# A change to a kernel

A Trainium2 kernel in raw Bass for eight cores. Each change is traced through the code before it is run; then its result is given, and at the end why.

## The inputs

From the reference program:

~~~python
D_MODEL = 1024
BATCH = 32
SEQ = 256
DEPTH = 1
DEC_BATCH = 2
DEC_SEQ = 1024
GRID_W = 64
D_A = 512
N_HEADS_A = 4
HEAD_A = D_A // N_HEADS_A
N_DIRS = 2
D_B = 512
N_POOL_GROUPS = 4
POOL_GROUP = D_B // N_POOL_GROUPS
POOL_WINDOWS = (2, 4, 8, 16)
D_FF = -(-8 * D_MODEL // (3 * 256)) * 256
CHUNK = 32
EPS = 1e-6
SPLITS = [D_A, 2 * D_A, 3 * D_A, 4 * D_A, 5 * D_A, 5 * D_A + D_B, 5 * D_A + D_B + D_MODEL]
IN_COLS = 5 * D_A + D_B + 2 * D_MODEL
def setup_inputs(seed: int = 0) -> dict:
    key = jax.random.key(seed)
    ks = jax.random.split(key, 20)
    nrm = lambda k, shape, scale: jax.random.normal(k, shape, jnp.float32) * scale
    return {
        'x_prompt': nrm(ks[0], (BATCH, SEQ, D_MODEL), 1.0),
        'x_sample': nrm(ks[1], (DEC_BATCH, DEC_SEQ, D_MODEL), 1.0),
        'state_hgrn': nrm(ks[2], (DEC_BATCH, DEPTH, N_DIRS, N_HEADS_A, HEAD_A, HEAD_A), 0.5),
        'c': nrm(ks[3], (DEC_BATCH, D_MODEL), 1.0),
        'c_ctx': nrm(ks[4], (D_MODEL,), 1.0),
        'w_ada': nrm(ks[5], (DEPTH, D_MODEL, 6 * D_MODEL), D_MODEL ** -0.5),
        'b_ada': nrm(ks[6], (DEPTH, 6 * D_MODEL), 0.02),
        'norm1_g': 1.0 + nrm(ks[7], (DEPTH, D_MODEL), 0.05),
        'w_in': nrm(ks[8], (DEPTH, D_MODEL, IN_COLS), D_MODEL ** -0.5),
        'hgrn_lb_logits': nrm(ks[9], (DEPTH + 1, N_DIRS, D_A), 0.5),
        'hgrn_norm_g': 1.0 + nrm(ks[10], (DEPTH, D_A), 0.05),
        'w_branch_a': nrm(ks[11], (DEPTH, D_A, D_MODEL), D_A ** -0.5),
        'pool_w': nrm(ks[12], (DEPTH, N_POOL_GROUPS, POOL_GROUP, POOL_GROUP), POOL_GROUP ** -0.5),
        'pool_scale': 1.0 + nrm(ks[13], (DEPTH, D_B), 0.05),
        'w_branch_b': nrm(ks[14], (DEPTH, D_B, D_MODEL), D_B ** -0.5),
        'w_out': nrm(ks[15], (DEPTH, D_MODEL, D_MODEL), D_MODEL ** -0.5),
        'norm2_g': 1.0 + nrm(ks[16], (DEPTH, D_MODEL), 0.05),
        'w_ffn_in': nrm(ks[17], (DEPTH, D_MODEL, 2 * D_FF), D_MODEL ** -0.5),
        'w_ffn_out': nrm(ks[18], (DEPTH, D_FF, D_MODEL), D_FF ** -0.5),
        'final_g': 1.0 + nrm(ks[19], (D_MODEL,), 0.05),
    }
~~~

## The kernel

This version passes the check below. Parts that the changes do not touch are left out, as marked.

~~~python
import collections
import numpy as np
import ml_dtypes
import concourse.bass as bass
import concourse.mybir as mybir
from concourse.bass_utils import run_bass_kernel_spmd
F32 = mybir.dt.float32
BF16 = mybir.dt.bfloat16
U16 = mybir.dt.uint16
AF = mybir.ActivationFunctionType
ALU = mybir.AluOpType
AX = mybir.AxisListType
D = 1024
KC = 8
T = 1280
NT = 10
D_A = 512
D_FF = 2816
FC = 22
IN_COLS = 5120
EPS = 1e-6
CH = 128
HALF = 64
TGS = [(0, 512, 0), (512, 512, 0), (1024, 256, 1)]
N_CORES = 8
SLOT = 4096
def _pool_consts():
    wins = (2, 4, 8, 16)
    p1 = np.zeros((4, 256, 256), np.float32)
# ... lines 30 to 39 left out
    p2 = np.zeros((4, 1024, 1024), np.float32)
# ... lines 41 to 55 left out
    p1, _, p2, _ = _pool_consts()
# ... lines 57 to 70 left out
    return spans, offs, total
SPANS, POOL_B, POOL_COLS = _pool_tiles()
POOL_LOADS = ((0, 2), (2, 3), (3, 4))
POOL_A = [SPANS[g][0][2] for g in (0, 0, 2, 3)]
POOL_N = [1, 1, 2, 3]
POOL_W = [POOL_B[g1 - 1] + 512 - POOL_A[g0] for g0, g1 in POOL_LOADS]
def _scan_consts():
    s = np.arange(128)[:, None]
    t = np.arange(128)[None, :]
    mf = np.tile((s <= t).astype(np.uint16), (1, 4))
    mb = np.tile((s >= t).astype(np.uint16), (1, 4))
    rmask = np.ones((128, T), np.float32)
    rmask[:, ::CH] = 0.0
    return mf, mb, rmask
def _colT(v, n):
    return np.ascontiguousarray(np.asarray(v, np.float32).reshape(n, 128).T)
def tg_of(i):
    return 0 if i < 4 else (1 if i < 8 else 2)
def plan():
    order = []
# ... lines 91 to 93 left out
    order += [("gs", 0, 0), ("gs", 0, 1), ("v", 0), ("v", 1), ("v", 2), ("ge", 0, 0), ("v", 3), ("v", 4), ("v", 5), ("ge", 0, 1),
              ("v", 6), ("v", 7), ("v", 8), ("v", 9), ("zog", 0), ("zog", 1), ("tr", 0, 0, 0), ("tr", 0, 0, 1)]
    order += [("sc", 0, tg, 0) for tg in range(3)]
    order += [("zog", 2), ("tr", 0, 1, 0), ("tr", 0, 1, 1)]
    order += [("sc", 0, tg, 1) for tg in range(3)]
    order += [("zog", 3), ("ada", 4)]
    zp = [("zp", i) for i in range(NT)]
    p1 = [[("p1", g, tg) for tg in range(3)] for g in range(4)]
    p2 = [[("p2", g, tg) for tg in range(3)] for g in range(4)]
    for hh in range(3):
        nx = hh + 1
        on = [[("on", hh - 1, tg)] if hh >= 1 else [] for tg in range(3)]
        order += [("u", hh, 0, 0), ("u", hh, 0, 1), ("st", hh, 0)] + on[1] + [("pf", nx, 0)]
        if hh == 2:
            order.append(("ada", 5))
        order += [("u", hh, 1, 0), ("u", hh, 1, 1), ("st", hh, 1)] + on[2] + [("pf", nx, 1)]
        order += [("u", hh, 2, 0), ("u", hh, 2, 1), ("st", hh, 2), ("pf", nx, 2)]
        order += [("gl", nx), ("end", hh)] + [("pq", nx, tg) for tg in range(3)]
        order += [("gs", nx, 0), ("gs", nx, 1), ("po", hh, 0), ("po", hh, 1), ("ge", nx, 0), ("po", hh, 2), ("nm", hh, 0)]
        order += zp[3 * hh:3 * hh + 2] + [("ge", nx, 1), zp[3 * hh + 2], ("nm", hh, 1)]
        if hh == 2:
            order.append(("ada", 6))
        order += [("tr", nx, 0, 0), ("tr", nx, 0, 1)] + [("sc", nx, tg, 0) for tg in range(3)]
        order += [("tr", nx, 1, 0), ("tr", nx, 1, 1)] + [("sc", nx, tg, 1) for tg in range(3)]
        order += [("on", hh, 0), ("nm", hh, 2)]
    order += [zp[9], ("u", 3, 0, 0), ("u", 3, 0, 1), ("st", 3, 0), ("on", 2, 1), ("mg", 0, 0), ("u", 3, 1, 0), ("u", 3, 1, 1),
              ("st", 3, 1), ("on", 2, 2)] + p1[0] + [("u", 3, 2, 0), ("u", 3, 2, 1), ("st", 3, 2)] + p2[0] + p1[1]
    order += [("mg", 0, 1)] + p2[1] + [("ada", 7), ("mg", 0, 2), ("ada", 8), ("end", 3), ("po", 3, 0), ("po", 3, 1), ("nm", 3, 0),
                                      ("po", 3, 2), ("nm", 3, 1), ("on", 3, 0)] + p1[2]
    order += [("nm", 3, 2), ("on", 3, 1), ("on", 3, 2), ("mg", 1, 0)] + p2[2] + [("mg", 1, 1)] + p1[3]
    order += [("mg", 1, 2)] + p2[3] + [("ada", 9)]
    for n_ in range(8):
        for tg in range(3):
            if n_ >= 2:
                order.append(("mg", n_, tg))
            order.append(("mb", n_, tg))
        if n_ in (4, 6):
            order.append(("ada", 8 + n_ // 2))
    for tg in range(3):
        wo = [("wo", n2, tg) for n2 in range(8)]
# ... lines 134 to 140 left out
    for tg in range(3):
# ... lines 142 to 148 left out
PSUM_OF = {"ada": 1, "rms": 1, "rb": 1, "v": 1, "zp": 1, "zog": 3, "pf": 2, "pq": 1, "tr": 1, "sc": 1, "u": 1, "po": 1,
           "nm": 1, "p1": 1, "p2": 1, "mg": 2, "mb": 2, "wo": 1, "ff": 2, "fo": 1}
POOL_OF = {"rb": "r", "wo": "l", "ff": "l", "fo": "l", "u": "u", "pf": "g", "pq": "g", "tr": "u", "sc": "u", "po": "o", "nm": "u", "zp": "g", "p1": "g", "p2": "g"}
PSUM_POOL = lambda it: "g" if (it[0] == "ada" and 4 <= it[1] < 10) or (it[0] == "mg" and it[1] < 2) else POOL_OF.get(it[0], "all")
BANKS = {"u": (0, 1), "g": (2, 3, 4), "o": (5, 6, 7), "all": tuple(range(8)), "l": tuple(range(7)), "r": (7,)}
GRP = ((0, 1, 2, 3), (4, 5, 6, 7), (8, 9))
def psum_plan(order):
    turn = collections.Counter()
    full, held, tiles = 0, {}, {}
    for it in order:
        for sub in range(PSUM_OF.get(it[0], 0)):
            pool = PSUM_POOL(it)
            b = BANKS[pool][turn[pool] % len(BANKS[pool])]
            turn[pool] += 1
            full += 1
            tiles[(it, sub)] = (b, full, held.get(b))
            held[b] = (it, sub)
    return tiles
def rank_of(order):
    seen, rank = collections.Counter(), {}
    for it in order:
        seen[it[0]] += 1
        rank[it] = seen[it[0]]
    return rank
ORDER = plan()
TILES = psum_plan(ORDER)
N = rank_of(ORDER)
def build_nc():
    from contextlib import ExitStack
    nc = bass.Bass("TRN2", target_bir_lowering=False)
    def din(name, shape, dt=F32):
        return nc.dram_tensor(name, list(shape), dt, kind="ExternalInput").ap()
    x_d = din("x", [128, KC, T])
    cT_d = din("cT", [128, 16])
    s0_d = din("s0", [128, 4, 2, 128])
    fneg_d = din("fneg", [128, 2, NT])
    poolM_d = din("poolM", [128, POOL_COLS], BF16)
    invc_d = din("invc", [4, T])
    mf_d = din("mf", [128, 512], U16)
    mb_d = din("mb", [128, 512], U16)
    rmask_d = din("rmask", [128, T], BF16)
    idb_d = din("idb", [128, 128], BF16)
    w_ada_d = din("w_ada", [12, 128, KC * 512])
    b_adaT_d = din("b_adaT", [128, 48])
    n1gT_d = din("n1gT", [128, 8])
    n2gT_d = din("n2gT", [128, 8])
    fgT_d = din("fgT", [128, 8])
    w_v_d = din("w_v", [128, KC * 512])
    w_head_d = din("w_head", [4, 128, 3 * KC * 128])
# ... lines 198 to 208 left out
    y_d = nc.dram_tensor("y", [128, KC, T], F32, kind="ExternalOutput").ap()
    st_d = nc.dram_tensor("st", [5, 2, 4, 128, 128], F32, kind="ExternalOutput").ap()
    stack = ExitStack()
    with stack:
        ARENA = 212800
        arena = nc.alloc_sbuf_tensor("arena", [128, ARENA // 4], F32)
        base = nc.lookup_mloc(arena).addr
        off = [0]
        def at(name, shape, dt, where):
            return nc.alloc_sbuf_tensor_at(name, list(shape), dt, offset=base + where)
        def alloc(name, shape, dt):
            nbytes = int(np.prod(shape[1:])) * (4 if dt == F32 else 2)
            where = off[0]
            off[0] += (nbytes + 31) // 32 * 32
            assert off[0] <= ARENA, (name, off[0])
            return at(name, shape, dt, where)
        xT = alloc("xT", [128, KC, T], F32)
        sct = at("sct", [128, 2, T], BF16, 0)
        sbf = at("sbf", [128, 2, NT, 128], BF16, 5120)
        ring2 = at("ring2", [128, SLOT], BF16, 10240)
        pstr = at("pstr", [128, max(POOL_W)], BF16, 18432)
        pmT = at("pmT", [128, T], BF16, 18432 + 2 * max(POOL_W))
        invb = at("invb", [128, T], F32, 18432 + 2 * max(POOL_W) + 2 * T)
        assert 18432 + 2 * max(POOL_W) + 6 * T <= off[0]
        hT = alloc("hT", [128, KC, T], BF16)
        ring = alloc("ring", [128, 2, SLOT], BF16)
        identb = alloc("identb", [128, 128], BF16)
        onesb = alloc("onesb", [128, 128], BF16)
        mfm = alloc("mfm", [128, 512], U16)
        mbm = alloc("mbm", [128, 512], U16)
        cT = alloc("cT", [128, 16], F32)
        scT = alloc("scT", [128, 2, 8], BF16)
        badaT = alloc("badaT", [128, 48], F32)
        modT = alloc("modT", [128, 48, 2], F32)
        g1c = alloc("g1c", [128, 8], F32)
        g2c = alloc("g2c", [128, 8], F32)
        fgc = alloc("fgc", [128, 8], F32)
        G1 = alloc("G1", [128, 8, 2], F32)
        G2 = alloc("G2", [128, 8, 2], F32)
# ... lines 248 to 271 left out
        qT = alloc("qT", [128, 2, 2, T], BF16)
        kT = alloc("kT", [128, 2, T], BF16)
# ... lines 274 to 299 left out
        banks = [nc.alloc_psum_tensor("ps%d" % i, [128, 512], F32) for i in range(8)]
        def sem(name):
            return stack.enter_context(nc.semaphore(name))
# ... lines 303 to 305 left out
        d_st, d_y = [sem("d_st0"), sem("d_st1")], sem("d_y")
        t_full, t_sq = sem("t_full"), sem("t_sq")
        a_lb, a_lno, a_sc, a_sq, a_rs, a_h, a_v, a_zp = [
            sem("a_" + s) for s in ("lb", "lno", "sc", "sq", "rs", "h", "v", "zp")]
        a_zog, a_q, a_sg, a_lf, a_cs, a_ex, a_kt = [
            sem("a_" + s) for s in ("zog", "q", "sg", "lf", "cs", "ex", "kt")]
        a_s2, a_osq, a_ors, a_ob, a_gate, a_ff = [sem("a_" + s) for s in ("s2", "osq", "ors", "ob", "gate", "ff")]
        v_set, v_lbd, v_om, v_mod, v_G, v_nt, v_v = [
            sem("v_" + s) for s in ("set", "lbd", "om", "mod", "G", "nt", "v")]
        v_ti, v_bb, v_kd, v_qq, v_kt, v_S = [sem("v_" + s) for s in ("ti", "bb", "kd", "qq", "kt", "S")]
        v_sc, v_on, v_oa, v_pm, v_m, v_mg, v_act, v_res, v_fin = [
            sem("v_" + s) for s in ("sc", "on", "oa", "pm", "m", "mg", "act", "res", "fin")]
        p_z, p_sb, p_end = [sem("p_" + s) for s in ("z", "sb", "end")]
        p_lm, p_h1, p_mc = [sem("p_" + s) for s in ("lm", "h1", "mc")]
        def full(it, sub):
            return TILES[(it, sub)][1]
        def ps_of(it, sub):
            return banks[TILES[(it, sub)][0]]
        def freed(it, sub):
            kind, n = it[0], N[it]
            if kind == "v":
# ... lines 327 to 341 left out
        wblocks, wb_of, wslot, wturn, wprev = [], {}, [], [], []
        in_slot = [[] for _ in range(10)]
        def add_block(key, src, slot):
            k = len(wblocks)
            wb_of[key] = k
            wblocks.append(src)
            wslot.append(slot)
            wprev.append(in_slot[slot][-1] if in_slot[slot] else None)
            in_slot[slot].append(k)
            wturn.append(len(in_slot[slot]))
        for b in range(4):
            add_block(("ada", b), w_ada_d[b], b % 2)
        add_block(("h", 0), w_head_d[0], 0)
        add_block("v", w_v_d, 1)
        add_block("zog", w_zog_d, 2)
        add_block(("h", 1), w_head_d[1], 0)
        add_block(("ada", 4), w_ada_d[4], 1)
        add_block("zp", w_zp_d, 1)
        add_block(("h", 2), w_head_d[2], 2)
        add_block(("h", 3), w_head_d[3], 0)
        for b in range(5, 8):
            add_block(("ada", b), w_ada_d[b], 2)
        add_block(("ada", 8), w_ada_d[8], 1)
        add_block(("ada", 9), w_ada_d[9], 3)
        add_block(("m", 0), w_mrg_d[0], 0)
        add_block(("m", 1), w_mrg_d[1], 1)
        add_block(("m", 2), w_mrg_d[2], 3)
        late = [(("m", 3), w_mrg_d[3]), (("m", 4), w_mrg_d[4]), (("ada", 10), w_ada_d[10]), (("m", 5), w_mrg_d[5]),
                (("m", 6), w_mrg_d[6]), (("ada", 11), w_ada_d[11]), (("m", 7), w_mrg_d[7])]
        late += [(("o", b), wout_d[b]) for b in range(2)]
        late += [(("f", b), wffin_d[b]) for b in range(11)] + [(("fo", b), wffout_d[b]) for b in (6, 7)]
        for b in range(6):
# ... lines 374 to 376 left out
        WKEY = {"ada": lambda it: ("ada", it[1]), "v": lambda it: "v", "zp": lambda it: "zp",
                "zog": lambda it: "zog", "pf": lambda it: ("h", it[1]), "pq": lambda it: ("h", it[1]), "mg": lambda it: ("m", it[1]), "mb": lambda it: ("m", it[1]),
                "wo": lambda it: ("o", it[1] // 4), "ff": lambda it: ("f", it[1] // 2), "fo": lambda it: ("fo", it[1])}
        begins, ends, through = {}, {}, {}
        for it in ORDER:
# ... lines 382 to 386 left out
        BEGINS = {it: k for k, it in begins.items()}
        NEXT_IN = {wprev[k]: k for k in range(len(wblocks)) if wprev[k] is not None}
        LOAD_AFTER = {it: NEXT_IN[k] for k, it in ends.items() if k in NEXT_IN}
        def wtile(k, o, shp):
            n_el = int(np.prod(shp))
            return slots[wslot[k]][:, o:o + n_el].rearrange("p (a b) -> p a b", a=shp[0])
# ... lines 393 to 395 left out
        N_SMALL = 16 * (len(small) + 1)
        def v_s_of(hh, dr, c):
            p = c if dr == 0 else NT - 1 - c
            return 20 * hh + 2 * p + dr + 1
        @block.tensor
        def _(pe):
            def bank_for(it, sub):
                b, _, before = TILES[(it, sub)]
                if before is not None:
                    s, v = freed(*before)
                    pe.wait_ge(s, v)
                return banks[b]
            def feat(pt, w, tg):
                t0, n, g = TGS[tg]
                for kc in range(KC):
                    ins = pe.matmul(pt[:, 0:n], w[:, kc, :], hT[:, kc, t0:t0 + n], start=kc == 0, stop=kc == KC - 1)
                ins.then_inc(t_full, 1)
            for it in ORDER:
# ... lines 414 to 475 left out
                elif kind == "tr":
# ... lines 477 to 479 left out
                    pe.wait_ge(v_set, 1)
                    pe.wait_ge(v_kd, 2 * hh + dr + 1)
                    for i in tiles:
                        o = (i - 8 * part) * 128
                        ins = pe.transpose(ptb[:, o:o + 128], kT[:, dr, i * 128:(i + 1) * 128], identb[:])
                    ins.then_inc(t_full, 1)
                elif kind == "sc":
                    _, hh, tg, dr = it
                    t0, n, g = TGS[tg]
                    pt = bank_for(it, 0)
                    pe.wait_ge(v_kd, 2 * hh + dr + 1)
                    pe.wait_ge(v_qq, 2 * hh + dr + 1)
                    for i in range(t0 // 128, (t0 + n) // 128):
                        o, m = i * 128 - t0, i * 128 + HALF
                        near, far = (slice(m - HALF, m), slice(m, m + HALF)) if dr == 0 else (
                            slice(m, m + HALF), slice(m - HALF, m))
                        on, of = near.start - i * 128, far.start - i * 128
                        pe.matmul(pt[:, o + of:o + of + HALF], kT[:, dr, i * 128:(i + 1) * 128],
                                  qT[:, hh % 2, dr, far], start=True, stop=True)
                        ins = pe.matmul(pt[on:on + HALF, o + on:o + on + HALF], kT[:, dr, near],
                                        qT[:, hh % 2, dr, near], start=True, stop=True)
                    ins.then_inc(t_full, 1)
                elif kind == "u":
                    _, hh, g_, dr = it
                    pt = bank_for(it, 0)
                    pe.wait_ge(v_kt if dr == 0 else a_kt, 2 * (hh + 1))
                    pe.wait_ge(v_v, 5)
                    pe.wait_ge(a_v, 5)
                    for q, p in enumerate(GRP[g_]):
                        c = p if dr == 0 else NT - 1 - p
# ... lines 510 to 512 left out
                elif kind == "po":
# ... lines 514 to 516 left out
                    pe.wait_ge(p_sb, 18 * (hh + 1))
                    pe.wait_ge(v_sc, 6 * (hh + 1))
                    for i in range(t0 // 128, (t0 + n) // 128):
                        c = slice(i * 128, (i + 1) * 128)
# ... lines 521 to 529 left out
                elif kind == "nm":
# ... lines 531 to 533 left out
                    pe.wait_ge(a_osq, N[it])
                    pe.matmul(pt[:, 0:n], onesb[:], sqb[:, it[2], 0:n], start=True, stop=True).then_inc(t_full, 1)
                elif kind == "p1":
                    _, g, tg = it
                    t0, n, _ = TGS[tg]
                    pt = bank_for(it, 0)
                    pe.wait_ge(a_zp, NT)
                    pe.wait_ge(d_pm, 16 * POOL_N[g])
                    ch = slice(g * 128, (g + 1) * 128)
# ... lines 543 to 560 left out
                elif kind == "p2":
# ... lines 562 to 565 left out
                    pe.wait_ge(v_pm, N[it])
                    pe.matmul(pt[:, 0:n], pwb[:, g, :], pmT[:, TGS[tg][0]:TGS[tg][0] + n], start=True, stop=True).then_inc(t_full, 1)
                elif kind == "mg":
                    _, n_, tg = it
                    feat(bank_for(it, 0), wtile(k, 0, (KC, 128)), tg)
                    feat(bank_for(it, 1), wtile(k, KC * 128, (KC, 128)), tg)
                elif kind == "mb":
                    _, n_, tg = it
                    t0, n, g = TGS[tg]
                    pe.wait_ge(v_oa, 12)
                    pe.wait_ge(a_ob, N[("p2", 3, 2)])
                    for sub, src in ((0, oaT), (1, obT)):
                        pt = bank_for(it, sub)
                        w = wtile(k, 2 * KC * 128 + 512 * sub, (4, 128))
                        for e in range(4):
                            ins = pe.matmul(pt[:, 0:n], w[:, e, :], src[:, e, t0:t0 + n], start=e == 0, stop=e == 3)
                        ins.then_inc(t_full, 1)
                elif kind == "wo":
                    _, n2, tg = it
                    t0, n, g = TGS[tg]
                    w = wtile(k, 0, (KC, 512))
                    pt = bank_for(it, 0)
                    pe.wait_ge(v_mg, N[("mb", 7, tg)])
                    for kc in range(KC):
                        ins = pe.matmul(pt[:, 0:n], w[:, kc, (n2 % 4) * 128:(n2 % 4 + 1) * 128],
# ... lines 591 to 608 left out
        def _(act):
# ... lines 610 to 613 left out
            for it in ORDER:
# ... lines 615 to 626 left out
                if kind in ("wo", "fo"):
# ... lines 628 to 635 left out
                    else:
                        act.wait_ge(t_full, full(("nm", 3, 2) if lay == 1 else ("rb", 1, 2), 0))
                    act.activation(sqb[:, n2 % 4, 0:n], xT[:, n2, t0:t0 + n], AF.Square, bias=0.0, scale=1.0).then_inc(a_s2, 1)
                if kind in ("rms", "rb"):
# ... lines 640 to 646 left out
                    act.activation(rstd[:, t0:t0 + n], rstd[:, t0:t0 + n], AF.Exp, bias=0.0, scale=-0.5).then_inc(a_rs, 1)
                elif kind == "mod":
                    _, layer, tg = it
                    t0, n, g = TGS[tg]
                    act.wait_ge(v_mod, 2 if layer == 0 else 8)
                    for kc in range(KC):
                        act.wait_ge(v_nt, 24 * layer + 8 * tg + kc + 1)
                        act.activation(hT[:, kc, t0:t0 + n], ntmp[:, kc % 2, 0:n], AF.Identity,
                                       bias=modT[:, 24 * layer + kc, g:g + 1], scale=1.0).then_inc(a_h, 1)
                elif kind == "zp" or (kind == "v" and it[1] % 2 == 1):
                    act.wait_ge(t_full, full(it, 0))
                    act.copy((vtok if kind == "v" else zpool)[:, it[1], :],
                             ps_of(it, 0)[:]).then_inc(a_v if kind == "v" else a_zp, 1)
                elif kind == "zog":
                    hh = it[1]
                    for tg in range(3):
                        t0, n, g = TGS[tg]
                        act.wait_ge(t_full, full(it, tg))
                        act.activation(oaT[:, hh, t0:t0 + n], ps_of(it, tg)[:, 0:n], AF.Silu, bias=0.0,
                                       scale=1.0).then_inc(a_zog, 1)
                elif kind == "pf":
                    _, hh, tg = it
                    t0, n, g = TGS[tg]
                    for dr in range(2):
                        if hh >= 1:
                            act.wait_ge(a_lf, 2 * (hh - 1) + dr + 1)
                            act.wait_ge(v_kd, 2 * (hh - 1) + dr + 1)
                        act.wait_ge(t_full, full(it, dr))
                        act.activation(SGt[:, dr, t0:t0 + n], ps_of(it, dr)[:, 0:n], AF.Sigmoid, bias=0.0,
                                       scale=1.0).then_inc(a_sg, 1)
                elif kind == "gl":
# ... lines 678 to 682 left out
                    for dr in range(2):
                        li = dr * 4 + hh
                        if hh >= 1:
                            act.wait_ge(v_kd, 2 * (hh - 1) + dr + 1)
                        act.wait_ge(a_sg, 6 * hh + 5 + dr)
                        act.activation(LFt[:, dr, 8:8 + T], SGt[:, dr, :], AF.Ln, bias=lbc[:, li:li + 1],
                                       scale=omlb[:, li:li + 1]).then_inc(a_lf, 1)
                elif kind == "pq":
                    _, hh, tg = it
                    t0, n, g = TGS[tg]
                    if hh >= 1:
                        act.wait_ge(v_qq, 2 * hh)
                    act.wait_ge(t_full, full(it, 0))
                    act.copy(q32[:, t0:t0 + n], ps_of(it, 0)[:, 0:n]).then_inc(a_q, 1)
                elif kind == "ge":
                    _, hh, dr = it
                    act.wait_ge(v_bb, 2 * hh + dr + 1)
                    act.wait_ge(a_lf, 2 * hh + dr + 1)
                    act.wait_ge(a_lno, 1)
# ... lines 702 to 733 left out
                elif kind == "nm":
# ... lines 735 to 737 left out
                    if hh >= 1:
                        act.wait_ge(v_on, N[("on", hh - 1, tg)])
                    act.activation(rstd[:, t0:t0 + n], ps_of(it, 0)[:, 0:n], AF.Ln, bias=EPS,
                                   scale=1.0 / 128).then_inc(a_ors, 1)
                    act.wait_ge(a_ors, 2 * N[it] - 1)
                    act.activation(rstd[:, t0:t0 + n], rstd[:, t0:t0 + n], AF.Exp, bias=0.0, scale=-0.5).then_inc(a_ors, 1)
                elif kind == "p2" and it[2] == 2:
                    g = it[1]
                    for tg in range(3):
                        t0, n, _ = TGS[tg]
                        act.wait_ge(t_full, full(("p2", g, tg), 0))
                        act.activation(obT[:, g, t0:t0 + n], ps_of(("p2", g, tg), 0)[:, 0:n], AF.Copy, bias=0.0,
                                       scale=psc[:, g:g + 1]).then_inc(a_ob, 1)
                elif kind == "mg":
                    _, n_, tg = it
                    t0, n, g = TGS[tg]
                    for br in range(2):
                        act.wait_ge(t_full, full(it, br))
                        if n_ == 0:
                            act.wait_ge(a_lf, 8)
                            act.wait_ge(v_kd, 8)
                        elif n_ == 1:
                            act.wait_ge(v_kd, 8)
                        else:
                            act.wait_ge(v_m, 2 * N[("mb", n_ - 2, tg)])
                        act.activation(gates[n_ % 2][:, br, t0:t0 + n], ps_of(it, br)[:, 0:n], AF.Sigmoid, bias=0.0,
                                       scale=1.0).then_inc(a_gate, 1)
# ... lines 765 to 767 left out
                    if N[it] > 2:
                        act.wait_ge(v_act, N[it] - 2)
                    else:
                        act.wait_ge(v_mg, 24)
                    act.activation(silt[:, N[it] % 2, 0:n], ps_of(it, 0)[:, 0:n], AF.Silu, bias=0.0,
                                   scale=1.0).then_inc(a_ff, 1)
        @block.vector
        def _(dve):
            dve.memset(onesb[:], 1.0)
            dve.memset(LFt[:, :, 0:8], 0.0)
            dve.wait_ge(d_small, N_SMALL)
            dve.tensor_copy(pwb[:], pw32[:]).then_inc(v_set, 1)
            dve.tensor_tensor(lb1[:], lb0[:], lb1[:], ALU.subtract).then_inc(v_lbd, 1)
            dve.wait_ge(a_lb, 1)
            dve.tensor_scalar(omlb[:], lbc[:], -1.0, 1.0, ALU.mult, ALU.add).then_inc(v_om, 1)
            dve.tensor_scalar(omc[:], lbc[:], -1.0, 1.0, ALU.mult, ALU.add).then_inc(v_om, 1)
            dve.wait_ge(v_om, 2)
            dve.tensor_scalar(omc[:], omc[:], 1e-30, None, ALU.max, ALU.bypass).then_inc(v_om, 1)
            for it in ORDER:
                kind = it[0]
                if kind == "ada":
# ... lines 789 to 793 left out
                    if bb in (3, 9):
                        Gt, gcol, sc0 = (G1, g1c, 8) if bb == 3 else (G2, g2c, 32)
                        dve.wait_ge(v_mod, bb + 1)
                        for g in range(2):
                            dve.scalar_tensor_tensor(Gt[:, :, g], modT[:, sc0:sc0 + 8, g], 1.0, gcol[:], ALU.add,
# ... lines 799 to 813 left out
                elif kind == "v" and it[1] % 2 == 0:
                    dve.wait_ge(t_full, full(it, 0))
                    dve.tensor_copy(vtok[:, it[1], :], ps_of(it, 0)[:]).then_inc(v_v, 1)
                elif kind == "gs":
                    _, hh, dr = it
                    chunks = LFt[:, dr, 8:8 + T].rearrange("p (c t) -> p c t", t=CH)
                    dve.wait_ge(a_lf, 2 * hh + dr + 1)
                    if hh >= 1:
                        dve.wait_ge(v_qq, 2 * (hh - 1) + dr + 1)
                        dve.wait_ge(a_cs, 4 * (hh - 1) + 2 * (dr + 1))
                        dve.wait_ge(p_lm, 2 * (hh - 1) + dr + 1)
                    dve.tensor_reduce(h0c[:, dr, :], chunks[:, :, 0:HALF], AX.X, ALU.add).then_inc(v_ti, 1)
                    if dr == 0:
                        dve.wait_ge(v_ti, 5 * hh + 1)
                        dve.tensor_tensor(chunks[:, :, 0], chunks[:, :, 0], h0c[:, 0, :], ALU.subtract).then_inc(v_ti, 1)
                        dve.wait_ge(v_ti, 5 * hh + 2)
                        dve.tensor_tensor_scan(BBt[:, 0, :], rmask[:], LFt[:, 0, 8:8 + T], 0.0, ALU.mult,
                                               ALU.add).then_inc(v_bb, 1)
                    else:
                        dve.tensor_copy(lsv[:], chunks[:, :, CH - 1]).then_inc(v_ti, 1)
                        dve.wait_ge(v_ti, 5 * hh + 4)
                        dve.tensor_scalar(LFt[:, 1, 7:7 + T].rearrange("p (c t) -> p c t", t=CH)[:, :, 0], h0c[:, 1, :],
                                          -1.0, None, ALU.mult, ALU.bypass).then_inc(v_ti, 1)
                        dve.wait_ge(v_ti, 5 * hh + 5)
                        dve.tensor_tensor_scan(BBt[:, 1, :], rmask[:], LFt[:, 1, 7:7 + T], 0.0, ALU.mult,
                                               ALU.add).then_inc(v_bb, 1)
                elif kind == "ge":
                    _, hh, dr = it
                    if hh >= 1:
                        dve.wait_ge(t_full, full(("sc", hh - 1, 2, dr), 0))
                    dve.wait_ge(a_ex, 4 * hh + 2 * dr + 1)
                    dve.scalar_tensor_tensor(kT[:, dr, :], SGt[:, dr, :], 1.0, LFt[:, dr, 8:8 + T], ALU.subtract, ALU.mult,
                                             reverse0=True).then_inc(v_kd, 1)
                    dve.wait_ge(a_q, 3 * (hh + 1))
                    if hh >= 2:
                        dve.wait_ge(t_full, full(("po", hh - 2, 2), 0))
                    dve.wait_ge(a_ex, 4 * hh + 2 * dr + 2)
                    dve.tensor_tensor(qT[:, hh % 2, dr, :], q32[:], BBt[:, dr, :], ALU.mult).then_inc(v_qq, 1)
                elif kind == "tr" and it[2] == 0:
                    _, hh, dr, part = it
                    i0, nt_ = 8 * part, (8 if part == 0 else 2)
                    if hh >= 1:
                        dve.wait_ge(t_full, full(("u", hh - 1, 2, 0), 0))
                    dve.wait_ge(t_full, full(it, 0))
                    dve.tensor_copy(ktok[:, 0, i0 * 128:(i0 + nt_) * 128],
                                    ps_of(it, 0).bitcast(BF16)[:, 0:nt_ * 128]).then_inc(v_kt, 1)
                elif kind == "sc":
                    _, hh, tg, dr = it
                    t0, n, g = TGS[tg]
                    dve.wait_ge(p_z, 1)
                    if hh >= 1:
                        dve.wait_ge(t_full, full(("po", hh - 1, 2), 0))
                    dve.wait_ge(t_full, full(it, 0))
                    dve.copy_predicated(sct[:, dr, t0:t0 + n], (mfm if dr == 0 else mbm)[:, 0:n],
                                        ps_of(it, 0)[:, 0:n]).then_inc(v_sc, 1)
                elif kind == "st":
                    _, hh, g_ = it
                    dve.wait_ge(d_small, N_SMALL)
                    if hh >= 1:
                        dve.wait_ge(p_sb, 18 * hh)
                        dve.wait_ge(d_st[0], 16 * hh)
                        dve.wait_ge(d_st[1], 16 * hh)
                    dve.wait_ge(p_mc, 2 * (hh + 1))
                    for q, p in enumerate(GRP[g_]):
                        for dr in range(2):
                            c = p if dr == 0 else NT - 1 - p
                            U = ps_of(("u", hh, g_, dr), 0)[:, q * 128:(q + 1) * 128]
                            if q == 0:
                                dve.wait_ge(t_full, full(("u", hh, g_, dr), 0))
                            if (dr, c) in ((0, 8), (1, 9)):
                                dve.tensor_copy(Xb[:, dr, c, :], U).then_inc(v_S, 1)
                            elif (dr, c) in ((0, 0), (1, 7)):
                                dve.scalar_tensor_tensor(Xb[:, dr, c, :], s0t[:, hh, dr, :], ein[:, dr, c:c + 1], U, ALU.mult,
                                                         ALU.add).then_inc(v_S, 1)
                            else:
                                cp = c - 1 if dr == 0 else c + 1
                                dve.wait_ge(v_S, v_s_of(hh, dr, cp))
                                dve.scalar_tensor_tensor(Xb[:, dr, c, :], Xb[:, dr, cp, :], mcol[:, dr, c:c + 1], U,
                                                         ALU.mult, ALU.add).then_inc(v_S, 1)
                elif kind == "on":
                    _, hh, tg = it
                    t0, n, g = TGS[tg]
                    r = N[it] % 2
                    dve.wait_ge(a_ors, 2 * N[("nm", hh, tg)])
                    if N[it] > 2:
                        dve.wait_ge(v_oa, N[it] - 2)
                    dve.tensor_tensor(ntmp[:, r, 0:n], ps_of(("po", hh, tg), 0)[:, 0:n], rstd[:, t0:t0 + n],
                                      ALU.mult).then_inc(v_on, 1)
# ... lines 902 to 905 left out
                elif kind == "p1" and it[2] == 2:
                    g = it[1]
                    for tg in range(3):
                        t0, n, _ = TGS[tg]
                        dve.wait_ge(d_inv, 16 * (g + 1))
                        dve.wait_ge(t_full, full(("p1", g, tg), 0))
                        if g >= 1:
                            dve.wait_ge(t_full, full(("p2", g - 1, tg), 0))
                        dve.tensor_tensor(pmT[:, t0:t0 + n], ps_of(("p1", g, tg), 0)[:, 0:n], invb[:, t0:t0 + n],
                                          ALU.mult).then_inc(v_pm, 1)
# ... lines 916 to 953 left out
        def _(pool):
            def load_block(k):
                if wprev[k] is not None:
                    pool.wait_ge(t_full, through[wprev[k]])
                pool.dma_start(out=slots[wslot[k]][:, 0:wblocks[k].shape[1]], in_=wblocks[k]).then_inc(d_w[wslot[k]], 16)
            load_block(0)
            load_block(1)
            for it in ORDER:
# ... lines 962 to 1014 left out
                if it == ("sc", 3, 2, 1):
                    pool.wait_ge(v_qq, 8)
                    load_block(wb_of[("ada", 9)])
                if it in LOAD_AFTER:
# ... lines 1019 to 1023 left out
        def _(sp):
            def x_load(tg):
                t0, n, g = TGS[tg]
                for hf in range(2):
                    sp.dma_start(out=xT[:, 4 * hf:4 * hf + 4, t0:t0 + n],
                                 in_=x_d[:, 4 * hf:4 * hf + 4, t0:t0 + n]).then_inc(d_x[tg], 16)
            def pool_load(q):
                a = POOL_A[POOL_LOADS[q][0]]
                sp.dma_start(out=pstr[:, 0:POOL_W[q]], in_=poolM_d[:, a:a + POOL_W[q]]).then_inc(d_pm, 16)
            def inv_load(g):
                sp.dma_start(out=invb[:], in_=invc_d[g:g + 1, :].partition_broadcast(128)).then_inc(d_inv, 16)
            x_load(0)
            for tns, src in small:
                sp.dma_start(out=tns[:], in_=src).then_inc(d_small, 16)
            sp.dma_start(out=pw32[:], in_=poolw_d.rearrange("g c d -> c g d")).then_inc(d_small, 16)
            x_load(1)
            x_load(2)
            for it in ORDER:
                kind = it[0]
                if kind == "end":
                    hh = it[1]
                    for dr in range(2):
                        sp.wait_ge(p_end, 10 * hh + 5 * dr + 5)
                        sp.dma_start(out=st_d[:, dr, hh].rearrange("s d e -> d s e"), in_=Xb[:, dr, 1 - dr:NT:2, :]).then_inc(d_st[dr], 16)
                elif kind == "mod" and it[1] == 0 and it[2] == 2:
                    sp.wait_ge(v_nt, 24)
                    pool_load(0)
                    inv_load(0)
                elif kind == "p1" and it[2] == 2 and it[1] < 3:
                    if it[1] >= 1:
                        sp.wait_ge(t_full, full(it, 0))
                        pool_load(it[1])
                    sp.wait_ge(v_pm, 3 * (it[1] + 1))
                    inv_load(it[1] + 1)
                elif it == ("mb", 0, 0):
                    sp.wait_ge(t_full, max(full(("po", 3, 2), 0), full(("p2", 3, 2), 0), through[wb_of[("ada", 7)]]))
                    sp.wait_ge(v_pm, 12)
                    for tg in range(3):
                        x_load(tg)
                elif kind == "fin":
                    tg = it[1]
                    t0, n, g = TGS[tg]
                    for q in range(4):
                        sp.wait_ge(v_fin, 8 * tg + 2 * q + 2)
                        sp.dma_start(out=y_d[:, 2 * q:2 * q + 2, t0:t0 + n],
                                     in_=xT[:, 2 * q:2 * q + 2, t0:t0 + n]).then_inc(d_y, 16)
            sp.wait_ge(d_y, 16 * 12)
            sp.wait_ge(d_st[0], 64)
            sp.wait_ge(d_st[1], 64)
    return nc
_CACHE = {}
def kernel(x_prompt, x_sample, state_hgrn, c, c_ctx, w_ada, b_ada, norm1_g, w_in, hgrn_lb_logits, hgrn_norm_g,
# ... lines 1076 to 1083 left out
    p1, i1, p2, i2 = _CACHE["pc"]
    mf, mb, rmask = _CACHE["sc"]
# ... lines 1086 to 1091 left out
    def packed(pa):
        out = np.zeros((128, POOL_COLS), np.float32)
        for g in range(4):
            for i in range(8):
                j0, j1, o = SPANS[g][i]
                out[:, o:o + (j1 - j0) * 128] = pa[g, i * 128:(i + 1) * 128, j0 * 128:j1 * 128]
            out[:, POOL_B[g]:POOL_B[g] + 512] = p1T[g].reshape(2, 128, 256).transpose(1, 0, 2).reshape(128, 512)
        return out.astype(bf)
    poolA_prompt, poolA_sample = packed(poolA_prompt), packed(p2T)
    inv_prompt = np.concatenate([np.tile(i1, (1, 4)), i1], axis=1)
    inv_sample = np.concatenate([i2, i1], axis=1)
    lbl = f32(hgrn_lb_logits)
    def kmajor(w):
        w = f32(w)
        return w.reshape(-1, 128, w.shape[1]).transpose(1, 0, 2)
    def tiled(w, width):
        k = kmajor(w)
        return k.reshape(128, k.shape[1], -1, width).transpose(2, 0, 1, 3)
    def flat(a):
        return np.ascontiguousarray(a.reshape(a.shape[:a.ndim - 2] + (-1,)))
# ... lines 1112 to 1160 left out
        st = np.asarray(res.results[core]["st"], dtype=np.float32)
        for sgi, (kind, idx, q) in enumerate(plan[core]):
# ... lines 1163 to 1170 left out
~~~

## The check

Each version is built for the chip and then run in the instruction-level simulator with its race detector on. The run must end, and the outputs must be finite and agree with the reference within bounds. A version can fail by a data race, a semaphore race, a deadlock, NaN or inf, wrong values, a read of memory that it has not written, or a refusal by the build. The simulator fills memory that was never written with NaN and refuses most reads of bytes that still belong to an earlier tile.

## Change 1, to the kernel above

~~~diff
--- before.py
+++ after.py
@@ -100,28 +100,40 @@
     zp = [("zp", i) for i in range(NT)]
     p1 = [[("p1", g, tg) for tg in range(3)] for g in range(4)]
     p2 = [[("p2", g, tg) for tg in range(3)] for g in range(4)]
+    zc = [("zc", i) for i in range(NT)]
+    mg = [[("mg", n_, tg) for tg in range(3)] for n_ in range(2)]
     for hh in range(3):
         nx = hh + 1
         on = [[("on", hh - 1, tg)] if hh >= 1 else [] for tg in range(3)]
-        order += [("u", hh, 0, 0), ("u", hh, 0, 1), ("st", hh, 0)] + on[1] + [("pf", nx, 0)]
+        order += [("u", hh, 0, 0), ("u", hh, 0, 1), ("st", hh, 0)] + on[1]
+        if hh == 0:
+            order.append(("pf", nx, 0))
+        else:
+            order.append(("pf", nx, 1))
         if hh == 2:
             order.append(("ada", 5))
-        order += [("u", hh, 1, 0), ("u", hh, 1, 1), ("st", hh, 1)] + on[2] + [("pf", nx, 1)]
-        order += [("u", hh, 2, 0), ("u", hh, 2, 1), ("st", hh, 2), ("pf", nx, 2)]
+        order += [("u", hh, 1, 0), ("u", hh, 1, 1), ("st", hh, 1)] + on[2]
+        if hh == 0:
+            order.append(("pf", nx, 1))
+        else:
+            order.append(("pf", nx, 2))
+        order += [("u", hh, 2, 0), ("u", hh, 2, 1), ("st", hh, 2)]
+        if hh == 0:
+            order.append(("pf", nx, 2))
         order += [("gl", nx), ("end", hh)] + [("pq", nx, tg) for tg in range(3)]
-        order += [("gs", nx, 0), ("gs", nx, 1), ("po", hh, 0), ("po", hh, 1), ("ge", nx, 0), ("po", hh, 2), ("nm", hh, 0)]
-        order += zp[3 * hh:3 * hh + 2] + [("ge", nx, 1), zp[3 * hh + 2], ("nm", hh, 1)]
+        order += [("gs", nx, 0), ("gs", nx, 1), ("po", hh, 0), ("po", hh, 1), ("ge", nx, 0), ("po", hh, 2)]
+        order += zp[3 * hh:3 * hh + 3]
         if hh == 2:
             order.append(("ada", 6))
-        order += [("tr", nx, 0, 0), ("tr", nx, 0, 1)] + [("sc", nx, tg, 0) for tg in range(3)]
-        order += [("tr", nx, 1, 0), ("tr", nx, 1, 1)] + [("sc", nx, tg, 1) for tg in range(3)]
-        order += [("on", hh, 0), ("nm", hh, 2)]
-    order += [zp[9], ("u", 3, 0, 0), ("u", 3, 0, 1), ("st", 3, 0), ("on", 2, 1), ("mg", 0, 0), ("u", 3, 1, 0), ("u", 3, 1, 1),
-              ("st", 3, 1), ("on", 2, 2)] + p1[0] + [("u", 3, 2, 0), ("u", 3, 2, 1), ("st", 3, 2)] + p2[0] + p1[1]
-    order += [("mg", 0, 1)] + p2[1] + [("ada", 7), ("mg", 0, 2), ("ada", 8), ("end", 3), ("po", 3, 0), ("po", 3, 1), ("nm", 3, 0),
-                                      ("po", 3, 2), ("nm", 3, 1), ("on", 3, 0)] + p1[2]
-    order += [("nm", 3, 2), ("on", 3, 1), ("on", 3, 2), ("mg", 1, 0)] + p2[2] + [("mg", 1, 1)] + p1[3]
-    order += [("mg", 1, 2)] + p2[3] + [("ada", 9)]
+        order += [("tr", nx, 0, 0), ("tr", nx, 0, 1), ("ge", nx, 1)] + zc[3 * hh:3 * hh + 3]
+        order += [("sc", nx, tg, 0) for tg in range(3)] + [("nm", hh, tg) for tg in range(3)]
+        order.append(("pf", nx + 1, 0) if hh < 2 else mg[0][0])
+        order += [("tr", nx, 1, 0), ("tr", nx, 1, 1), ("on", hh, 0)] + [("sc", nx, tg, 1) for tg in range(3)]
+    order += [zp[9], zc[9], ("u", 3, 0, 0), ("u", 3, 0, 1), ("st", 3, 0), ("on", 2, 1), mg[0][1], ("u", 3, 1, 0), ("u", 3, 1, 1),
+              ("st", 3, 1), ("on", 2, 2), mg[0][2]] + p1[0] + [("u", 3, 2, 0), ("u", 3, 2, 1), ("st", 3, 2), mg[1][0]]
+    order += p2[0] + p1[1] + [("ada", 7), ("end", 3), ("po", 3, 0), ("po", 3, 1), ("po", 3, 2), mg[1][1]] + p2[1]
+    order += [("nm", 3, tg) for tg in range(3)] + p1[2] + [("on", 3, tg) for tg in range(3)] + [("ada", 8), mg[1][2]]
+    order += p2[2] + p1[3] + [("ada", 9)] + p2[3]
     for n_ in range(8):
         for tg in range(3):
             if n_ >= 2:
@@ -359,9 +371,8 @@
         add_block("zp", w_zp_d, 1)
         add_block(("h", 2), w_head_d[2], 2)
         add_block(("h", 3), w_head_d[3], 0)
-        for b in range(5, 8):
+        for b in range(5, 9):
             add_block(("ada", b), w_ada_d[b], 2)
-        add_block(("ada", 8), w_ada_d[8], 1)
         add_block(("ada", 9), w_ada_d[9], 3)
         add_block(("m", 0), w_mrg_d[0], 0)
         add_block(("m", 1), w_mrg_d[1], 1)
@@ -496,8 +507,14 @@
                         on, of = near.start - i * 128, far.start - i * 128
                         pe.matmul(pt[:, o + of:o + of + HALF], kT[:, dr, i * 128:(i + 1) * 128],
                                   qT[:, hh % 2, dr, far], start=True, stop=True)
-                        ins = pe.matmul(pt[on:on + HALF, o + on:o + on + HALF], kT[:, dr, near],
-                                        qT[:, hh % 2, dr, near], start=True, stop=True)
+                        j = i if dr == 0 else i - 1
+                        if 0 <= j < NT - 1:
+                            pair = kT[:, dr, j * 128:(j + 2) * 128].rearrange("p (a t) -> p a t", t=128)
+                            ins = pe.matmul(pt[:, o + on:o + on + HALF], pair[:, :, on:on + HALF], qT[:, hh % 2, dr, near],
+                                            start=True, stop=True)
+                        else:
+                            ins = pe.matmul(pt[on:on + HALF, o + on:o + on + HALF], kT[:, dr, near],
+                                            qT[:, hh % 2, dr, near], start=True, stop=True)
                     ins.then_inc(t_full, 1)
                 elif kind == "u":
                     _, hh, g_, dr = it
@@ -573,8 +590,9 @@
                     _, n_, tg = it
                     t0, n, g = TGS[tg]
                     pe.wait_ge(v_oa, 12)
-                    pe.wait_ge(a_ob, N[("p2", 3, 2)])
                     for sub, src in ((0, oaT), (1, obT)):
+                        if sub == 1:
+                            pe.wait_ge(a_ob, N[("p2", 3, 2)])
                         pt = bank_for(it, sub)
                         w = wtile(k, 2 * KC * 128 + 512 * sub, (4, 128))
                         for e in range(4):
@@ -653,10 +671,11 @@
                         act.wait_ge(v_nt, 24 * layer + 8 * tg + kc + 1)
                         act.activation(hT[:, kc, t0:t0 + n], ntmp[:, kc % 2, 0:n], AF.Identity,
                                        bias=modT[:, 24 * layer + kc, g:g + 1], scale=1.0).then_inc(a_h, 1)
-                elif kind == "zp" or (kind == "v" and it[1] % 2 == 1):
-                    act.wait_ge(t_full, full(it, 0))
+                elif kind == "zc" or (kind == "v" and it[1] % 2 == 1):
+                    done = it if kind == "v" else ("zp", it[1])
+                    act.wait_ge(t_full, full(done, 0))
                     act.copy((vtok if kind == "v" else zpool)[:, it[1], :],
-                             ps_of(it, 0)[:]).then_inc(a_v if kind == "v" else a_zp, 1)
+                             ps_of(done, 0)[:]).then_inc(a_v if kind == "v" else a_zp, 1)
                 elif kind == "zog":
                     hh = it[1]
                     for tg in range(3):
@@ -1055,8 +1074,8 @@
                         pool_load(it[1])
                     sp.wait_ge(v_pm, 3 * (it[1] + 1))
                     inv_load(it[1] + 1)
-                elif it == ("mb", 0, 0):
-                    sp.wait_ge(t_full, max(full(("po", 3, 2), 0), full(("p2", 3, 2), 0), through[wb_of[("ada", 7)]]))
+                elif it == ("mb", 2, 2):
+                    sp.wait_ge(t_full, max(full(("mb", 2, 2), 1), through[wb_of[("ada", 8)]]))
                     sp.wait_ge(v_pm, 12)
                     for tg in range(3):
                         x_load(tg)
~~~

### Trace

1. The hunks in order.
   - `plan()`: new kind `zc` (the ACT copy split from `zp`). `pf(nx+1,0)` and `mg` tiles move up, the `nm` tiles follow `sc`, `ge(nx,1)` follows `tr(nx,0,*)`, and `ada` 6 now precedes `ge(3,1)`. PSUM pools u and g are re-sequenced.
   - Weight blocks: `("ada",8)` moves from slot 1 to slot 2.
   - `sc` on PE: the near matmul takes a two-block `pair` as its stationary operand.
   - `mb`: the `a_ob` wait moves to `sub == 1`.
   - ACT: the copy to `zpool` happens at `zc`.
   - SP: the `x_load` trio moves from `("mb",0,0)` to `("mb",2,2)` with a new `t_full` target.

2. `sc` shapes. `pair` is kT columns `j*128:(j+2)*128`, viewed [128,2,128]. `pair[:, :, on:on+HALF]` is [128,2,64]: 128 stationary columns, one regular step of 128 between two runs. The moving operand is [128,64] and the output `pt[:, o+on:o+on+64]` is [128,64] in one bank. Partitions come from dim 0 alone, which suits the SBUF operand rule of the Trainium skill.
   - dr 0, i=0: j=0, on=0. Rows 0-63 get keys 0-63 of block 0, and rows 64-127 get keys 0-63 of block 1.
   - dr 0, i=5: blocks 5 and 6.
   - dr 0, i=9: j=9 is not below 9, so the old form runs.
   - dr 1, i=0: j=-1, old form. i=5: j=4, on=64; rows 0-63 come from block 4 and rows 64-127 from block 5, the right place. i=9: j=8, columns end at 1280 = T.

3. Do the foreign rows reach `sct`? Forward foreign rows have s≥64 with t<64, and `mf` is `s <= t`: zero. Backward ones have s<64 with t≥64, and `mb` is `s >= t`: zero. `copy_predicated` leaves those elements of `sct` alone. Both `v_kd` and `v_qq` at 2*hh+dr+1 cover the whole T of that direction, so the neighbour block is written too. The far matmul covers other columns of the same bank; every matmul here has `start=True` and none accumulates, so clearing has_written bits, as the Trainium skill's PSUM page describes it, loses nothing. Values are unchanged.

4. `zp` and `zc`. `zc` has no entry in `PSUM_OF` or `WKEY`, so it takes no bank and no weights. ACT waits `full(("zp",i),0)` and reads `ps_of(("zp",i),0)`; i ascends 0 to 9, so `a_zp` counts as before. `p1` waits `a_zp` at NT, and `zc[9]` stands before `u(3,0,0)`, hence before `p1[0]`. The `zp` release value in `freed` is left out.

5. g banks 2, 3, 4 rotate, so each tile succeeds the one three back. At hh=0: three `pq`, zp0-2, then `pf(2,0)` takes the banks of zp0 and zp1, released by zc0 and zc1, which ACT meets earlier. On ACT, `pf(2,0)` waits `a_lf` 1 and 2 plus...

6. Correction to step 5: `hh` inside that branch is the tile's own head, 2, so the waits are `a_lf` 3 and 4 and `v_kd` 3 and 4. `gl(1)` and both `ge(1,*)` stand earlier in DVE and ACT order, so SGt has been read before tg 0 is overwritten. `gl` still sees six `a_sg` steps per head in the same order. `("h",2)` follows zog in slot 2 and `("h",3)` follows `("h",1)` in slot 0, both loadable by then.

7. hh=2 and `ada` 6: can a circle form? Its predecessor in g is zp6, freed by zc6, which ACT reaches after `ge(3,1)`. DVE meets `ada` 6 before its own `ge(3,1)`. ACT's visible waits in `ge(3,1)` are `v_bb` 8 and `a_lf` 8 and `a_lno`; `gs(3,1)` precedes `ada` 6 on DVE, so those are met. Pool also reaches the load after `ada` 6 (for `ada` 7), waiting for PE, before any Pool work at `ge(3,1)`. Should ACT's `ge(3,1)` need Pool work keyed to that same item, a ring ACT, Pool, PE, ACT would close. The remaining ACT `ge` lines and the Pool ones are left out, so this remains a residual risk, not a finding.

8. u banks 0 and 1: `tr`,`tr`,`sc`x3,`nm`x3,`tr`,`tr`,`sc`x3. nm2 needs nm0's bank, read by ACT's Ln. ACT's `nm(hh,tg)` waits for `on(hh-1,tg)`, all earlier in DVE order. `tr(nx,1,0)` needs `v_kd` from `ge(nx,1)`, which follows `tr(nx,0,*)`; those need only dr 0. `po(hh,*)` precedes `nm`, and `N` keeps tg order 0,1,2, so `a_osq` matches. `on(hh,1)` and `on(hh,2)` precede the next `po`, which releases the o banks.

9. Tail g chain: `mg0_2`, `p1[0]`, `mg1_0`, `p2[0]`, `p1[1]`, `ada` 7, `mg1_1`, `p2[1]`, `p1[2]`, `ada` 8, `mg1_2`, `p2[2]`, `p1[3]`, `ada` 9, `p2[3]`. `p1` tiles are released together at `p1(g,2)` on DVE, which needs p2(g-1,*), issued earlier. `p1[1]` needs `a_ob` from ACT at `p2(0,2)`, after `mg1_0`, whose wait is `v_kd` 8: met. `ada` 7 takes p1(1,0)'s bank and DVE drains it after `p1(1,2)`. The first p2[3] tiles take p1(3,1) and p1(3,2). SP serves `inv_load` and `pool_load` in item order, with `end` 3 between g=1 and g=2; `st(3,2)` is already past. No circle appears.

10. Early gates: `mg[0][0]` on ACT waits `a_lf` 8 and `v_kd` 8 before writing `gates[0]`; `ge(3,1)` is already behind it. Block `("m",0)` follows `("h",3)`, ended at `pq(3,2)`.

11. Slot 2 now holds `ada` 5 to 8 in sequence; `wprev` makes each load wait on `through` of the one before. `("m",1)` in slot 1 now follows zp, ended at zp9, before `mg[1][0]`. ring2 spans bytes 10240-18431 of xT, beside pstr at 18432, so `ada` 8 overlaps no pool matrix. The late slot table is left out.

12. `x_load` over that region: the `t_full` wait on `full(("mb",2,2),1)` lies past `po(3,2)`, `p2(3,2)` and `ada` 8 in PE order, and the Trainium skill states matmuls complete in program order. `v_pm` 12 covers invb's readers. `sct` and `sbf` were last read by `po`. Only later items, from `wo` on, use fresh xT.

13. `mb` sub 0 reads `oaT` under `v_oa` 12; sub 1 waits `a_ob` 12 before reading `obT`. That closes the moved wait.

14. Weighing: the riskiest new access is the `pair` operand, closed by the mask in `_scan_consts` and the bound `0 <= j < NT - 1`. The only open matter is the hidden `ge` work on ACT and Pool around `ada` 6, which would be a hang. The forecast is a pass.

Verdict before the run: it passes the check (chance of passing: 75 in 100).

### Result

The version was refused by the build.

~~~text
AssertionError: matmul: the stationary operand (lhsT) lowers to [[2560, 128], [128, 2], [1, 64]], which must be a [K, M] pattern with exactly one free dimension (got 3 dims including the partition dim); slice or rearrange lhsT so its free dims merge (the compiler back end: "RHS AP can only have one free dimension")
  line 1099, in kernel: _CACHE["nc"] = build_nc()
  line 411, in build_nc: @block.tensor
  line 513, in _: ins = pe.matmul(pt[:, o + on:o + on + HALF], pair[:, :, on:on + HALF], qT[:, hh % 2, dr, near],
~~~

## Trying a fix

The message refuses the `sc` matmul at line 513: its stationary operand lowers to `[[2560, 128], [128, 2], [1, 64]]`, but one free dimension is required. `pair` has two blocks 128 columns apart, and `pair[:, :, on:on + HALF]` keeps 64 of each. A run of 64 does not meet a step of 128, so the dims cannot merge. The line that takes `pair[...]` set this off. A repair needs one run of keys. A run of 128 from `near.start` would, for `dr == 0`, multiply near queries by their own far keys, products that the near/far split keeps out. The 64-column `near` slice is one run. The masks discard the neighbour's rows, and the `else` arm already omits them, so only this operand is restored.

~~~diff
--- before.py
+++ after.py
@@ -508,12 +508,6 @@
                         pe.matmul(pt[:, o + of:o + of + HALF], kT[:, dr, i * 128:(i + 1) * 128],
                                   qT[:, hh % 2, dr, far], start=True, stop=True)
-                        j = i if dr == 0 else i - 1
-                        if 0 <= j < NT - 1:
-                            pair = kT[:, dr, j * 128:(j + 2) * 128].rearrange("p (a t) -> p a t", t=128)
-                            ins = pe.matmul(pt[:, o + on:o + on + HALF], pair[:, :, on:on + HALF], qT[:, hh % 2, dr, near],
-                                            start=True, stop=True)
-                        else:
-                            ins = pe.matmul(pt[on:on + HALF, o + on:o + on + HALF], kT[:, dr, near],
-                                            qT[:, hh % 2, dr, near], start=True, stop=True)
+                        ins = pe.matmul(pt[on:on + HALF, o + on:o + on + HALF], kT[:, dr, near],
+                                        qT[:, hh % 2, dr, near], start=True, stop=True)
                     ins.then_inc(t_full, 1)
                 elif kind == "u":
~~~

The near stationary operand again lowers to one free dimension of 64, and the reordering, `zc` split, slot move and late `x_load` stay. Unwritten near rows hold finite values of earlier tiles, since the ten `v` tiles filled all eight banks, and the masks drop them. The refusal may have hidden a deadlock: `ada` 6 needs the bank of `zp` 6, which ACT frees at `zc` 6 after `ge(3,1)`, whose left-out waits may need Pool. A pass is more likely than not. Chance of passing: 68 in 100.

The patched version deadlocked.

~~~text
DeadlockException: Deadlock detected!
simulate(): machine quiescent with 5 timeline(s) still parked — deadlock:
  Core 0: PE waits for ACT, ACT waits for PL, PL waits for PE.
  Core 0: PE is stuck at I-1554 (EventSemaphore, just before kernel.py:435): a_zp (Sem128) is 6 and must be >= 7. ACT I-5507 (TensorCopy, kernel.py:671) would add 1, but comes 7 instructions after I-5500, where ACT is stuck; 3 more instructions would add to it.
  Core 0: ACT is stuck at I-5500 (EventSemaphore, just before kernel.py:724): p_lm (Sem167) is 7 and must be >= 8. PL I-7771 (TensorTensor, kernel.py:992) would add 1, but comes 7 instructions after I-7764, where PL is stuck.
[cut]
~~~

### A second try, on top of the first

The refusal is gone; a deadlock that it hid now shows, the ring that step 7 left open. PE lacks `a_zp` 7, ACT lacks `p_lm` 8, and Pool waits for PE; the rest is cut. In `g`, `pq`, `zp` 6 to 8 and `ada` 6 rotate over three banks, so `ada` 6 reuses that of `zp` 6. ACT frees it at `zc` 6, after `ge(3,1)`, which lacks `p_lm` 8. At `ada` 6, Pool stops in `load_block` for `ada` 7 until PE has completed `ada` 6; its addition likely belongs to `ge(3,1)`. The placement of `("ada", 6)` before that `ge` set this off. A repair must let Pool reach `ge(3,1)` first and PE meet `ada` 6 before `mg[0][0]`. Placing it after the `zc` items does both and leaves the bank assignment alone.

~~~diff
--- before.py
+++ after.py
@@ -124,7 +124,7 @@
         order += [("gs", nx, 0), ("gs", nx, 1), ("po", hh, 0), ("po", hh, 1), ("ge", nx, 0), ("po", hh, 2)]
         order += zp[3 * hh:3 * hh + 3]
+        order += [("tr", nx, 0, 0), ("tr", nx, 0, 1), ("ge", nx, 1)] + zc[3 * hh:3 * hh + 3]
         if hh == 2:
             order.append(("ada", 6))
-        order += [("tr", nx, 0, 0), ("tr", nx, 0, 1), ("ge", nx, 1)] + zc[3 * hh:3 * hh + 3]
         order += [("sc", nx, tg, 0) for tg in range(3)] + [("nm", hh, tg) for tg in range(3)]
         order.append(("pf", nx + 1, 0) if hh < 2 else mg[0][0])
~~~

Pool now does its `ge(3,1)` work before it waits for PE's `ada` 6, so ACT can reach `zc` 6 and free the bank. Up to that point head 3 follows the order of heads 1 and 2, which ran. No `g` tile lies between the old and new places, so banks stay. `ada` 7 is still loaded well before its use. The reordered tail has yet to run and may hide another circle or a race at the late `x_load`. Chance of passing: 76 in 100.

The patched version passed the check.

The run confirms that both faults are cured for the check (the patched version was not run on a chip). Given up is the 128-column near operand; no run tested the remaining hunks alone. That Pool's addition belongs to `ge(3,1)`, and that Pool was held at the load of `ada` 7, was inferred: the lines of Pool's work are left out and the message is cut before it names Pool's wait. "A repair must let ... PE meet `ada` 6 before `mg[0][0]`" is too strong: that order only keeps the banks, and moving `zc` 6 ahead of `ge(3,1)` would also break the ring. "Up to that point head 3 follows the order" overlooks `("ada", 5)`, placed only at `hh == 2`, and that `pf(1,0)` stands after `st(0,0)` while `pf(2,0)` and `pf(3,0)` stand before the `st` items of their rounds.

## Why change 1 failed

The build's message gives the first rule: a stationary operand must be a [K, M] pattern with exactly one free dimension. Before the change, the plain `near` slice met it. The second rule is that no engine may wait, through others, for work later in its own order. Before the change, ACT copied `zp` 6 before `ge(3,1)`, and `ada` 6 came after that `ge` for every engine.

On a chip. The build refuses this version, so no program exists and nothing reaches a chip.

The trace in hindsight. Step 2 went wrong. It worked out the operand correctly, "[128,2,64]: 128 stationary columns, one regular step of 128 between two runs", and then let it through with "Partitions come from dim 0 alone, which suits the SBUF operand rule". That rule places partitions; how many free dims a stationary operand may have is a separate requirement. Step 14 named this operand as the riskiest access, yet closed it by the mask and the index bound, which concern values and range, not legality.

Step 7 described the ring of ACT, Pool and PE that the first try's run then hit. Naming it was right; step 14 still forecast a pass with it open. With the guessed Pool work unseen, the safe course was to compare with the old order, where `("ge", nx, 1)` stood before `("ada", 6)`. The first try left that order alone as well, and the second cured it. Step 11 also took slot 2 to be `ring2` without the printed slot table.

To carry over. When a change feeds a matmul a sliced, rearranged stationary operand, write out its step and count pairs after slicing and check that all free dims merge into one; a correct column count and in-range indices do not show that. When it also moves a bank's release past other work, check for each item that reuses the bank whether an engine waits there for it before doing work that the release needs.
